# A change to a kernel

A Trainium2 kernel in Tile. Each change is traced through the code before it is run; then its result is given, and at the end why.

## The inputs

From the reference program:

~~~python
D_MODEL = 1024
BATCH = 1
SEQ = 1024
DEPTH = 2
N_MIXERS = 4
ROPE_THETA = 500000.0
Q_BLOCK = 128
LN_EPS = 1e-5
RMS_EPS = 1e-6
MAX_POS_OFFSET = 4096
DIFF_HEADS = 8
DIFF_HEAD_DIM = 64
FOX_HEADS = 16
FOX_HEAD_DIM = 64
MLA_HEADS = 16
MLA_NOPE = 64
MLA_ROPE = 32
MLA_V = 64
MLA_Q_RANK = 384
MLA_KV_RANK = 256
MOBA_HEADS = 16
MOBA_HEAD_DIM = 64
MOBA_BLOCK = 256
MOBA_TOPK = 3
MOBA_Q_CHUNK = 32
PARTIAL_ROT = 64 // 4
D_FF = 2816
CONV_WIDTH = 3
DEEPNORM_ALPHA = (2 * DEPTH) ** 0.25
DEEPNORM_BETA = (8 * DEPTH) ** -0.25
kernel_name = 'hybrid_interleaved_diff_fox_mla_moba_convffn'
~~~

The reference program's inputs, by name, type and shape:

~~~text
x: float32 [1, 1024, 1024]
positions: int32 [1, 1024]
diff_w_qkv: float32 [1, 1024, 3072]
diff_lambda_q1: float32 [1, 64]
diff_lambda_k1: float32 [1, 64]
diff_lambda_q2: float32 [1, 64]
diff_lambda_k2: float32 [1, 64]
diff_subln_g: float32 [1, 128]
diff_w_o: float32 [1, 1024, 1024]
fox_w_in: float32 [1, 1024, 3088]
fox_b_f: float32 [1, 16]
fox_w_o: float32 [1, 1024, 1024]
mla_w_down: float32 [0, 1024, 672]
mla_q_norm_g: float32 [0, 384]
mla_kv_norm_g: float32 [0, 256]
mla_w_uq: float32 [0, 384, 1536]
mla_w_ukv: float32 [0, 256, 2048]
mla_w_o: float32 [0, 1024, 1024]
moba_w_qkv: float32 [0, 1024, 3072]
moba_w_o: float32 [0, 1024, 1024]
ffn_w_in: float32 [2, 1024, 5632]
ffn_conv_w: float32 [2, 3, 2816]
ffn_conv_b: float32 [2, 2816]
ffn_w_out: float32 [2, 2816, 1024]
ln1_g: float32 [2, 1024]
ln1_b: float32 [2, 1024]
ln2_g: float32 [2, 1024]
ln2_b: float32 [2, 1024]
~~~

## The kernel

This version passes the check below. Parts that the changes do not touch are left out, as marked.

~~~python
import math
from contextlib import ExitStack
from functools import partial
import numpy as np
import concourse.bass as bass
from concourse import mybir
F32 = mybir.dt.float32
F32R = mybir.dt.float32r
BF16 = mybir.dt.bfloat16
I32 = mybir.dt.int32
AF = mybir.ActivationFunctionType
ALU = mybir.AluOpType
AX = mybir.AxisListType
PSUM = bass.MemoryType.PSUM
DRAM = bass.MemoryType.DRAM
P = 128
S = 1024
D = 1024
KT = D // P
NP = 8
FF = 2816
NF = FF // P
DH = 64
ALPHA = math.sqrt(2.0)
LN_EPS = 1e-5
RMS_EPS = 1e-6
LAM_INIT = 0.2
BIG = 3.0e38
ROPE_THETA = 500000.0
AHEAD = 6
EARLY = 8
D_EV, D_ROT, D_CUT, D_TV = 1, 9, 14, 1
LAG, VLAG, W_C = 1, 0, 2
FL = 1
TR = ((0, 1), (2, 3, 4), (5, 6, 7), ())
PIN = 1
D_MV = 2
WARM, EARLY0 = 11, 4
D_RD = 4
PSF, PSN, PN17 = (0,), 3, 0
PN1, PN2, PN3 = 256, 0, 256
PF = (0, 0, 0, 0)
S2, S3 = 1, 0
M7, G4 = 15, 8
ORDER = (0, 2, 1, 3)
T_ST, N_R, N_A = 2, 4, 6
X0_A, X0_B, X1 = 1, 2.5, 12
W_V, FRAC = 1, 0
POOL_SUMS = (1, 2, 5, 6, 7)
class Trunk:
    def __init__(self, ctx, tc, ins, out):
        self.tc, self.nc = tc, tc.nc
        self.i, self.out = ins, out
        pool = lambda **k: ctx.enter_context(tc.tile_pool(**k))
        self.cp = pool(name="const", bufs=1)
        self.xp = pool(name="act", bufs=16)
        self.wp = pool(name="wgt", bufs=3)
        self.qp = pool(name="qkv", bufs=7)
        self.tp = pool(name="tmp", bufs=4)
        self.pp = pool(name="prob", bufs=5)
        self.tt = pool(name="probT", bufs=3)
        self.lp = pool(name="bcast", bufs=2)
        self.sp = pool(name="small", bufs=8)
        self.ps = pool(name="psS", bufs=2, space=PSUM)
        self.pm = pool(name="psM", bufs=4, space=PSUM)
        self.dr = pool(name="scr", bufs=1, space=DRAM)
        self.nid = 0
    def nm(self, s):
        self.nid += 1
        return f"{s}_{self.nid}"
    def small(self, w=1, tag="sm", bufs=8):
        return self.sp.tile([P, w], F32, tag=f"{tag}{w}", name=self.nm(tag), bufs=bufs)
    def tmp(self, dt=F32, pool=None, tag="t", **k):
        return (pool or self.tp).tile([P, 1024], dt, tag=tag, name=self.nm(tag), **k)
    def split(self, hi, lo, src, scale=None):
        nc = self.nc
        nc.scalar.activation(hi, src, AF.Copy, scale=1.0 if scale is None else scale)
        if scale is None:
            nc.vector.tensor_tensor(lo, src, hi.bitcast(F32), op=ALU.subtract)
        else:
            nc.vector.scalar_tensor_tensor(
                lo, src, scale, hi.bitcast(F32), op0=ALU.mult, op1=ALU.subtract)
    def mm3(self, out, wh, wl, xh, xl, start, stop, onto=False):
        mm = partial(self.nc.tensor.matmul, skip_group_check=onto)
        mm(out, wh, xh, start=start, stop=False)
        mm(out, wh, xl, start=False, stop=False)
        mm(out, wl, xh, start=False, stop=stop)
    def weight(self, src):
        return self.cut(self.fetch(src))
    def fetch(self, src):
        st = self.wp.tile([P, 1024], F32, tag="wst", name=self.nm("wst"), bufs=2)
        self.nc.sync.dma_start(st, src)
        return st
    def cut(self, st, alt=None):
        if alt:
            wh, wl = alt
        else:
            wh = self.wp.tile([P, 1024], F32R, tag="wh", name=self.nm("wh"))
            wl = self.wp.tile([P, 1024], F32R, tag="wl", name=self.nm("wl"))
        self.split(wh, wl, st)
        return wh, wl
    def consts(self):
        nc, cp, i = self.nc, self.cp, self.i
        self.ident = cp.tile([P, P], F32, name="ident")
        nc.sync.dma_start(self.ident, i["ident"])
        mask = self.spare()[:, :P]
        nc.sync.dma_start(mask, i["mask"])
        self.mask = cp.tile([P, 1024], BF16, name="mask")
        nc.gpsimd.memset(self.mask[:, :1024 - P], 0.0)
        nc.vector.tensor_scalar(self.mask[:, 1024 - P:], mask, -1.0, None, op0=ALU.mult)
        self.qz = [[cp.tile([P, P], F32R, name=f"qz{h}{b}") for b in range(2)] for h in range(2)]
        for h in range(2):
            for t in self.qz[h]:
                nc.gpsimd.memset(t[64 - 64 * h:128 - 64 * h, :].bitcast(F32), 0.0)
        self.nz = [0, 0]
        self.ones = cp.tile([P, P], F32, name="ones")
        nc.vector.memset(self.ones, 1.0)
        self.cw, self.cb = [], []
        for l in range(2):
            cw = cp.tile([P, NF, 3], F32, name=f"cw{l}")
            cb = cp.tile([P, NF], F32, name=f"cb{l}")
            nc.sync.dma_start(cw, i["cw"][l])
            nc.sync.dma_start(cb, i["cb"][l])
            self.cw.append(cw)
            self.cb.append(cb)
        self.eps_rms = cp.tile([P, 1], F32, name="eps_rms")
        nc.vector.memset(self.eps_rms, RMS_EPS)
        self.eps_ln = cp.tile([P, 1], F32, name="eps_ln")
        nc.vector.memset(self.eps_ln, LN_EPS)
        self.gsub = cp.tile([P, 1], F32, name="gsub")
        nc.sync.dma_start(self.gsub, i["subln"])
        nc.vector.tensor_scalar(self.gsub, self.gsub, (1.0 - LAM_INIT) * -0.5 / P, None, op0=ALU.mult)
    def lam(self):
        nc = self.nc
        lv = self.spare()[:, :4 * DH].rearrange("p (a d) -> p a d", a=4)
        nc.sync.dma_start(lv, self.i["lam"].broadcast_to([P, 4, DH]))
        d = self.cp.tile([P, 2], F32, name="lamd")
        for j in range(2):
            nc.vector.tensor_tensor(lv[:, 2 * j], lv[:, 2 * j], lv[:, 2 * j + 1], op=ALU.mult)
            nc.vector.tensor_reduce(d[:, j:j + 1], lv[:, 2 * j], axis=AX.X, op=ALU.add)
        nc.scalar.activation(d, d, AF.Exp)
        self.nlam = self.cp.tile([P, 1], F32, name="nlam")
        nc.vector.tensor_tensor(self.nlam, d[:, 1:2], d[:, 0:1], op=ALU.subtract)
        nc.vector.tensor_scalar(self.nlam, self.nlam, -LAM_INIT, None, op0=ALU.add)
    def spare(self, dt=F32):
        return self.qp.tile([P, 1024], dt, tag="q1", name=self.nm("sp"))
    def rope_angles(self):
        nc, q = self.nc, self.nc.gpsimd
        rot = self.rot = self.cp.tile([P, 2], F32, name="rot")
        nc.scalar.dma_start(rot, self.i["rot"])
        pos = self.spare(I32)[:, :P]
        nc.scalar.dma_start(pos, self.i["pos"])
        a = self.spare()
        self.angles = [a[:, j * P:j * P + P] for j in range(4)]
        self.tab = a[:, 2 * P:4 * P]
        return pos
# ... lines 157 to 175 left out
    def rope_tables(self):
# ... lines 177 to 181 left out
        tab = self.lp.tile([P, 1024], F32, tag="lg", name="rope")
        turns = tab.rearrange("p (k s j) -> p s k j", s=2, j=P)
        self.cos, self.sin = turns[:, 0], turns[:, 1]
        dr = self.dr.tile([64, 1024], F32, name="rope")
# ... lines 186 to 193 left out
    def exp_table(self):
        nc = self.nc
        with self.tc.tile_critical():
            nc.scalar.preload_act_table_set("natural_log_exp_and_others")
            for t in self.angles[2:]:
                nc.scalar.copy(t[:, :1], t[:, :1])
    def xtile(self, which):
        return self.xp.tile([P, 512], F32R, tag=which, name=self.nm(which))
    def load_x(self, c, kts=range(0, KT, 2)):
        for kt in kts:
            st = self.tmp(pool=self.pp, tag="p")
            self.nc.sync.dma_start(
                st.rearrange("p (k n) -> p k n", k=2),
                self.i["xT"][:, kt:kt + 2, c * 512:c * 512 + 512])
            for j in range(2):
                h, l = self.xtile("xh"), self.xtile("xl")
                self.split(h, l, st[:, j * 512:j * 512 + 512])
                self.xh[kt + j, c], self.xl[kt + j, c] = h, l
    def dense_steps(self, ps, wh, wl, c, m=P):
        for kt in range(KT):
            self.mm3(ps, wh[:, kt * m:kt * m + m], wl[:, kt * m:kt * m + m],
                     self.xh[kt, c], self.xl[kt, c], kt == 0, kt == KT - 1)
            yield
    def dense(self, *a):
        for _ in self.dense_steps(*a):
            pass
    def mbank(self):
        return self.pm.tile([P, 512], F32, tag="m", name=self.nm("m"))
    def sbank(self):
        return self.ps.tile([P, 1024], F32, tag="s", name=self.nm("s"))
    def qtile(self, par):
        return self.qp.tile([P, 1024], F32R, tag=f"q{par}", name=self.nm("q"))
    def split_q(self, par, src, lo, scale, sl):
        x, y = par
        self.split(x[:, sl], lo, src, scale)
        return x[:, sl], y[:, sl], lo
    def move_q(self, x, y, lo, l):
        dma = lambda d, s: self.nc.sync.dma_start(d.bitcast(F32), s.bitcast(F32))
        if l == 0:
            dma(y[64:128], x[64:128])
            dma(x[64:128], lo[0:64])
            dma(y[0:64], lo[64:128])
        else:
            dma(y[0:64], x[64:128])
            dma(x[64:128], lo[0:64])
            dma(y[64:128], lo[64:128])
    def split_k(self, par, src, sl):
        a, b, lo = [t[:, sl] for t in par[:3]]
        self.split(a, lo, src)
        return (a, b, lo, par[3][:, sl] if len(par) > 3 else None)
    def move_k(self, a, b, lo, lo1):
        dma = lambda d, s: self.nc.sync.dma_start(d.bitcast(F32), s.bitcast(F32))
        dma(b[0:64], a[64:128])
        dma(b[64:128], a[64:128])
        dma(a[64:128], a[0:64])
        if lo1 is not None:
            dma(lo1[0:64], lo[64:128])
    def after(self, n, fn, *args):
        self.queue.append([n, partial(fn, *args)])
    def later(self, fn, *args):
        if self.fill is None:
            fn(*args)
        else:
            self.after(D_MV, fn, *args)
    def step(self):
        next(self.fill, None)
        self.pulse()
    def pulse(self):
        for e in self.queue:
            e[0] -= 1
        due = [e for e in self.queue if e[0] <= 0]
        self.queue = [e for e in self.queue if e[0] > 0]
        for e in due:
            e[1]()
    def ahead(self, i):
        if i < len(self.slabs):
            self.stage[i] = self.fetch(self.slabs[i])
    def ready(self, i):
        if i < len(self.slabs):
            self.w[i] = self.cut(self.stage.pop(i))
    def first_loads(self, pos):
        nc = self.nc
        st = [self.wp.tile([P, 1024], F32, tag="wst", name=self.nm("wst"), bufs=2) for _ in range(2)]
        for s in range(2):
            self.w[s] = [self.wp.tile([P, 1024], F32R, tag=t, name=self.nm(t)) for t in ("wh", "wl")]
# ... lines 279 to 289 left out
    def warm(self):
        nc = self.nc
        w = self.spare(BF16)[:, :512]
        nc.vector.memset(w, 0.0)
        ps = self.mbank()
        for _ in range(WARM):
            nc.tensor.matmul(ps, w[:, :P], w, start=True, stop=True)
# ... lines 297 to 379 left out
    def result(self, l, s, c, ps, dst, t):
        sl = slice(c * 512, c * 512 + 512)
        if dst is not None:
            self.nc.scalar.activation(dst[:, sl], ps, AF.Copy, scale=-DH ** -0.5 if s == 0 else 1.0)
        elif s == 0:
            lo = self.tp.tile([P, 512], F32R, tag="sq", name=self.nm("ql"), bufs=1)
            self.later(self.move_q, *self.split_q(t[:2], ps, lo, -DH ** -0.5, sl), l)
        else:
            self.later(self.move_k, *self.split_k((*t[2:5], t[7]), ps, sl))
    def halves(self, dst, t, c):
        sl = slice(c * 512, c * 512 + 512)
        q, k = dst[0][:, sl], dst[1][:, sl]
        self.later(self.move_q, *self.split_q(t[:2], q, q.bitcast(F32R), None, sl), 0)
        self.later(self.move_k, *self.split_k(t[2:5], k, sl))
    def gather(self, dst, r, c, other=None):
        if "t" not in r:
            r["t"] = self.tmp()
        t = r["t"][:, c * 512:c * 512 + 512]
        for j, x in enumerate(dst[:2]):
            q = other if other and j else self.nc.sync
            for h in range(2):
                rows = 64 * j + 32 * h
                n = slice(c * 512 + h * 256, c * 512 + h * 256 + 256)
                q.dma_start(t[rows:rows + 32, :256], x[48:80, n])
                for y in range(2):
                    q.dma_start(t[rows + y:rows + 32:2, 256:], x[49 - y:80:2, n])
    def turn(self, dst, r, c):
        nc = self.nc
        t = r["t"][:, c * 512:c * 512 + 512]
        r1, r2 = [x.rearrange("p (k j) -> p k j", j=P) for x in (t[:, :256], t[:, 256:])]
        cs = slice(2 * c, 2 * c + 2)
        nc.vector.tensor_tensor(r2, r2, self.sin[:, cs], op=ALU.mult)
        nc.vector.tensor_tensor(r1, r1, self.cos[:, cs], op=ALU.mult)
        nc.vector.tensor_tensor(r2, r2, r1, op=ALU.add)
        for j, x in enumerate(dst[:2]):
            for h in range(2):
                rows = 64 * j + 32 * h
                nc.sync.dma_start(x[48:80, c * 512 + h * 256:c * 512 + h * 256 + 256], t[rows:rows + 32, 256:])
    def turn_v(self, l, g, vf, va, vb, wait=False):
        tb = self.mbank()
        for j in range(4):
            self.nc.tensor.transpose(tb[:, j * P:j * P + P],
                                     vf[:, (4 * g + j) * P:(4 * g + j + 1) * P], self.ident)
        if wait:
            self.after(D_TV, self.cut_v, l, g, tb, va, vb)
        else:
            self.cut_v(l, g, tb, va, vb)
    def cut_v(self, l, g, tb, va, vb):
        if l == 0:
            self.split(va[:, g * 512:g * 512 + 512], vb[:, g * 512:g * 512 + 512], tb)
        else:
            t3 = tb.rearrange("p (k d) -> p k d", k=4)
            v3 = [t.rearrange("p (k d) -> p k d", k=8)[:, 4 * g:4 * g + 4] for t in (va, vb)]
            for h in range(2):
                self.split(v3[h][:, :, 64 * h:64 * h + 64],
                           v3[h][:, :, 64 - 64 * h:128 - 64 * h], t3[:, :, 64 * h:64 * h + 64])
    def scores(self, q, kd, kl, h, qt, l):
# ... lines 437 to 444 left out
        for c in range((ln + 511) // 512):
            ks = slice(c * 512, min(ln, c * 512 + 512))
            nc.tensor.matmul(sb[:, ks], q[:, qt * P:qt * P + P], kd[:, ks], start=True, stop=False)
            nc.tensor.matmul(sb[:, ks], qz[:m], kl[:m, ks], start=False, stop=True)
        return sb, ln
    def top(self, sb, ln):
        mn = self.small(tag="nm")
        self.nc.vector.tensor_tensor_reduce(sb[:, :ln], sb[:, :ln], self.mask[:, 1024 - ln:], 1.0, BIG,
                                            ALU.add, ALU.min, mn)
        return mn
    def groups(self, p):
        return ((0, 4), (4, 8)) if p < NP - 1 else ((0, 4), (4, 6), (6, 8))
    def diff_jobs(self, p, t):
        jobs = []
        for q0, q1 in self.groups(p):
            pts = []
            for qt in range(q0, q1):
                pr = {}
                jobs += [(qt, partial(self.diff_scores, p, t, qt, j, pr, pts)) for j in range(2)]
            jobs[-1] += (Values(self, 0, p, q0, q1, pts, t),)
        return jobs
    def ptile(self, l, p, h, qt):
        if l == 0:
            src = "tttp" "pppt" if p == NP - 1 else "hlpp" "pppp"
        elif p < NP - 1:
            src = ("hlpp" "pptp", "pthl" "pptp")[h]
        else:
            src = ("ttpp" "pptp", "ttpp" "tptp")[h]
        k = src[qt]
        if k in "hl":
            return self.tmp(pool=self.wp, tag="w" + k)
        return self.tmp() if k == "t" else self.tmp(pool=self.pp, tag="p")
    def diff_scores(self, p, t, qt, j, pr, pts):
# ... lines 478 to 480 left out
        yield
        pt = self.tmp(pool=self.wp, tag="wst", bufs=2) if j else self.ptile(0, p, 0, qt)
        nc.scalar.activation(pt[:, :ln], sb[:, :ln], AF.Exp, bias=mn, scale=-1.0, accum_out=lsum)
        yield
        rs = self.small(tag="rs")
        nc.vector.reciprocal(rs, lsum)
        if j == 0:
            nc.vector.tensor_scalar(pt[:, :ln], pt[:, :ln], rs, None, op0=ALU.mult)
            pr["p"] = pt
        else:
            p0 = pr["p"][:, :ln]
            nc.vector.tensor_tensor(rs, rs, self.nlam, op=ALU.mult)
            nc.vector.scalar_tensor_tensor(p0, pt[:, :ln], rs, p0, op0=ALU.mult, op1=ALU.add)
            pts.append(pr["p"])
        yield
    def of_tile(self, p):
        if p not in self.ofs:
            self.ofs[p] = self.otile()
        return self.ofs[p]
    def diff_values(self, of, ob, q0, q1):
        nc, w = self.nc, (q1 - q0) * P
        osl = of[:, q0 * P:q1 * P]
        nc.scalar.copy(osl, ob[:, :w])
        rd = self.tp.tile([P, 512], F32, tag="sq", name=self.nm("sq"), bufs=1)[:, :w]
        nc.scalar.activation(rd, osl, AF.Square)
        for _ in range(1 + FL):
            yield
        ms = self.mbank()[:, :w]
        nc.tensor.matmul(ms, self.ones, rd, start=True, stop=True)
        nc.scalar.activation(rd, ms, AF.Ln, scale=1.0 / P, bias=self.eps_rms)
        nc.scalar.activation(rd, rd, AF.Exp, scale=-0.5)
        nc.vector.scalar_tensor_tensor(ms, ms, P * RMS_EPS, rd, op0=ALU.add, op1=ALU.mult)
        nc.vector.scalar_tensor_tensor(osl, osl, self.gsub, rd, op0=ALU.mult, op1=ALU.mult)
        nc.vector.tensor_tensor(ms, ms, rd, op=ALU.mult)
        nc.vector.scalar_tensor_tensor(osl, ms, -3.0 * P, osl, op0=ALU.add, op1=ALU.mult)
    def otile(self):
        return self.tp.tile([P, 1024], F32, tag="of", name=self.nm("of"), bufs=1)
    def gate_logits(self, c):
        nc = self.nc
        if c == 0:
            st = self.tmp()[:, :P]
            nc.sync.dma_start(st, self.i["wf"])
            self.wf = [self.cp.tile([P, 128], F32R, name=f"wf{j}") for j in range(2)]
            self.split(*self.wf, st)
            self.bf = self.cp.tile([16, 1], F32, name="bf")
            nc.sync.dma_start(self.bf, self.i["bf"])
            self.z = self.tmp()
            self.zd = self.dr.tile([16, 1024], F32, name="zd")
            self.tri = self.cp.tile([P, P], F32, name="tri")
# ... lines 530 to 536 left out
    def forget_gates(self):
        nc = self.nc
        nc.sync.dma_start(self.zd, self.z[:16])
        w = self.tmp(pool=self.pp, tag="p")
        z, e, u, l, c = [w[:, j * P:j * P + P] for j in range(5)]
        nc.sync.dma_start(z, self.zd.rearrange("h (b t) -> (h b) t", t=P))
        nc.vector.scalar_tensor_tensor(u, z, -1.0, z, op0=ALU.mult, op1=ALU.max)
        nc.scalar.activation(e, u, AF.Exp, scale=-1.0)
        nc.vector.tensor_scalar(u, e, 2.0, None, op0=ALU.add)
        nc.vector.reciprocal(u, u)
        nc.vector.tensor_tensor(e, e, u, op=ALU.mult)
        nc.vector.tensor_tensor(u, e, e, op=ALU.mult)
        nc.vector.tensor_scalar(l, u, 1.0 / 17, None, op0=ALU.mult)
        for k in (15, 13, 11, 9, 7, 5, 3, 1):
            nc.vector.scalar_tensor_tensor(l, l, 1.0 / k, u if k > 1 else e, op0=ALU.add, op1=ALU.mult)
        nc.vector.tensor_scalar(z, z, 0.0, None, op0=ALU.min)
        nc.vector.scalar_tensor_tensor(l, l, -2.0, z, op0=ALU.mult, op1=ALU.add)
        nc.vector.tensor_tensor_scan(c, self.ones, l, 0.0, op0=ALU.mult, op1=ALU.add)
        self.c, self.cw8 = c, w
    def forget_sums(self):
        nc, c = self.nc, self.c
        tb = self.mbank()
        nc.tensor.matmul(tb[:, 0:1], self.tri, c[:, P - 1:P], start=True, stop=True)
        nc.vector.tensor_scalar(c, c, tb[:, 0:1], None, op0=ALU.add)
        self.cd = self.dr.tile([2, 16, 1024], F32, name="cd")
        w = self.cw8
        hl = [w[:, j * P:j * P + P].bitcast(F32R) for j in (5, 6)]
        self.split(*hl, c)
        for j in range(2):
            nc.sync.dma_start(self.cd[j].rearrange("h (b t) -> (h b) t", t=P), hl[j].bitcast(F32))
    def load_c(self, p, t):
        for h in range(2):
            self.nc.sync.dma_start(t[(4, 7)[h]][64:66, :].bitcast(F32), self.cd[:, 2 * p + h, :])
    def fox_jobs(self, p, t):
        jobs = []
        for q0, q1 in self.groups(p):
            for h in range(2):
                pts = []
                jobs += [(qt, partial(self.fox_scores, p, h, t, qt, pts)) for qt in range(q0, q1)]
                jobs[-1] += (Values(self, 1, p, q0, q1, pts, t, h),)
        return jobs
    def fox_scores(self, p, h, t, qt, pts):
# ... lines 579 to 581 left out
        yield
        pt = self.ptile(1, p, h, qt)
        nc.scalar.activation(pt[:, :ln], sb[:, :ln], AF.Exp, bias=mn, scale=-1.0, accum_out=lsum)
        yield
        rs = self.small(tag="rs")
        nc.vector.reciprocal(rs, lsum)
        nc.vector.tensor_scalar(pt[:, :ln], pt[:, :ln], rs, None, op0=ALU.mult)
        pts.append(pt)
        yield
    def fox_values(self, of, ob, q0, q1, h):
        r, w = 64 * h, (q1 - q0) * P
        osl = of[r:r + 64, q0 * P:q1 * P]
        self.nc.scalar.copy(osl, ob[64 - r:128 - r, :w])
        yield
        self.nc.vector.tensor_tensor(osl, ob[r:r + 64, :w], osl, op=ALU.add)
    def attention(self, l):
        nc = self.nc
        self.od = self.dr.tile([NP, P, 1024], F32, name=f"od{l}")
        tiles = lambda p: [self.qtile((p + l) % 2) for _ in range(7)] + (
            [self.lp.tile([P, 1024], F32R, tag="lg", name=self.nm("kl"))] if l else [])
        self.slabs = [self.i[f"w{l}"][s * NP + p] for p in range(NP) for s in range(3)]
        self.slabs += [self.i[f"wo{l}"][k] for k in range(8)]
        self.w, self.stage, self.queue = {}, {}, []
# ... lines 605 to 611 left out
        self.first_pair(l, cur) if l else self.first_pair_rotary(cur)
        live, values = [], []
        for p in range(NP):
            nxt = tiles(p + 1) if p < NP - 1 else None
            if nxt is not None:
                self.fill, n = self.project(l, p + 1, nxt), 48
            else:
# ... lines 619 to 628 left out
            def steps(goal):
                nonlocal done
                while done < min(goal - 0.5, n):
                    self.step()
                    done += 1
            for job in jobs:
                live, values = self.tick(live, values, job)
                w = job[0] + 1 + W_C - (W_V * self.coming(values) if l == 0 else 0)
                acc += w
                goal = base + (n - base) * acc / total
                steps(done + (goal - done) * FRAC)
                values = self.tock(values)
                steps(goal)
            while done < n:
# ... lines 643 to 646 left out
        self.fill, n = self.out_late(l), 12
        while live or values:
            live, values = self.tick(live, values, None)
            values = self.tock(values)
            for _ in range(min(n, T_ST)):
                self.step()
                n -= 1
        for _ in range(n):
            self.step()
        self.load_o(7, self.ofs[NP - 1])
        for _ in self.fill:
            self.pulse()
    def tick(self, live, values, job):
        ready = []
        if job is not None:
            g = job[1]()
            next(g)
            live = live + [[g, 0, job[2] if len(job) > 2 else None]]
        for v in values:
            v.products()
        for v in values:
            v.evacuate()
        keep = []
        for e in live:
            e[1] += 1
            if e[1] == 1 + LAG:
                next(e[0])
            elif e[1] == 2 + LAG:
                next(e[0])
            if e[1] == 2 + LAG + VLAG:
                if e[2] is not None:
                    ready.append(e[2])
            else:
                keep.append(e)
        return keep, values + ready
    def coming(self, values):
        n = sum(v.left() for v in values)
        return min(n, 1 if values and values[0].l == 0 else 2)
    def tock(self, values):
        n = 1 if values and values[0].l == 0 else 2
        for v in values:
            n -= v.turn(n)
        for v in values:
            v.finish()
        return [v for v in values if not v.over]
    def accumulate(self, acc, ps, alpha):
        if alpha is None:
            self.nc.vector.tensor_tensor(acc, ps, acc, op=ALU.add)
        else:
            self.nc.vector.scalar_tensor_tensor(acc, acc, alpha, ps, op0=ALU.mult, op1=ALU.add)
    def fetch_o(self, l, k):
        t = self.lp.tile([P, 1024], F32, tag="lg", name=self.nm("og")) if l == 0 and k < 2 else self.tmp()
        self.nc.sync.dma_start(t, self.od[k])
        self.og[k] = t
    def load_o(self, k, src=None, cs=(0, 1)):
        src = self.og[k] if src is None else src
        for c in cs:
            self.oh[k, c], self.ol[k, c] = self.xtile("xh"), self.xtile("xl")
            self.split(self.oh[k, c], self.ol[k, c], src[:, c * 512:c * 512 + 512])
    def o_lhs(self, k, tt):
        ts = slice(tt % 4 * P, tt % 4 * P + P)
        return self.oh[k, tt // 4][:, ts], self.ol[k, tt // 4][:, ts]
    def acc_tiles(self, l, src):
        acc = []
        for tt in range(8):
            a = self.qp.tile([P, 1024], F32, tag=f"q{self.own}", name=self.nm("acc")) if tt < 7 else \
                self.tmp(pool=self.pp, tag="p")
            self.nc.sync.dma_start(a, src[tt])
            acc.append(a)
        return acc
    def accumulate(self, tt, n, ps, alpha, norm=None):
        a = self.acc[tt][:, n * 512:n * 512 + 512]
        self.nc.vector.scalar_tensor_tensor(
            a, a, alpha, ps, op0=ALU.mult, op1=ALU.add,
            **({} if norm is None else {"accum_out": norm.sums[:, tt, n:n + 1]}))
    def out_mm(self, ps, k, tt, n, first, last):
        wh, wl = self.w[24 + k]
        ns = slice(n * 512, n * 512 + 512)
        self.mm3(ps, *self.o_lhs(k, tt), wh[:, ns], wl[:, ns], k == first, k == last)
    def out_ahead(self, l, c):
        if c == 0:
            self.oh, self.ol, self.og = {}, {}, {}
            self.fetch_o(l, 0)
            self.after(8, self.load_o, 0, None, (0,))
        else:
            self.ahead(25)
            self.after(3, self.load_o, 0, None, (1,))
            self.after(4, self.fetch_o, l, 1)
            self.after(6, self.ready, 25)
            self.after(8, self.load_o, 1)
# ... lines 737 to 761 left out
    def out_late(self, l):
# ... lines 763 to 768 left out
        def finished(tt, n, ps):
            self.after(1, self.accumulate, tt, n, ps, 1.0, norm)
            if n:
                st = []
                self.after(2, lambda: st.append(norm.stats(tt)))
                self.after(N_R, lambda: norm.root(st[0]))
                self.after(N_A, lambda: norm.apply(st[0], tt))
        for k in range(4, 7):
# ... lines 777 to 779 left out
            if k == 4:
                self.w[31] = self.cut(self.stage.pop(31), [
                    self.tt.tile([P, 1024], F32R, tag="pt", name=self.nm("wa")) for _ in range(2)])
        for (tt, n), ps in bank.items():
# ... lines 784 to 786 left out
        for tt in range(2, 8):
# ... lines 788 to 799 left out
        self.w.clear()
    def transposes(self, acc, c, kts=range(KT), pair=False):
        for kt in kts:
            tb = self.sbank()[:, :512] if pair else self.mbank()
            for j in range(4):
                self.nc.tensor.transpose(tb[:, j * P:j * P + P],
                                         acc[4 * c + j][:, kt * P:kt * P + P], self.ident)
            h, l = self.xtile("xh"), self.xtile("xl")
            self.split(h, l, tb)
            self.xh[kt, c], self.xl[kt, c] = h, l
    def turned(self, kt, c):
        tb = self.mbank()
        for j in range(4):
            self.nc.tensor.transpose(tb[:, j * P:j * P + P],
                                     self.acc[4 * c + j][:, kt * P:kt * P + P], self.ident)
        return tb
    def x_first(self, kt):
        tb = self.turned(kt, 0)
        if kt % 2 == 0:
            self.xf[kt] = self.tmp(pool=self.pp, tag="p")
        self.nc.scalar.copy(self.x_raw(kt), tb)
        self.x_split(1 + kt // 4, kt % 4, tb)
    def x_raw(self, kt):
        return self.xf[kt - kt % 2][:, kt % 2 * 512:kt % 2 * 512 + 512]
# ... lines 824 to 827 left out
        def t1(i):
            if i % 2 == 0:
                sums.append(self.tmp())
            sub(s1(i), self.turned(i, 1), self.x_raw(i))
            self.x_split(5, i, s1(i))
        def t2(i):
            tb = self.turned(i + 4, 1)
            sub(s1(i), tb, s1(i))
            self.x_split(3, i, tb)
        def t3(i):
            sub(self.x_raw(i), s1(i), self.x_raw(i))
            self.x_split(7, i, self.x_raw(i))
        def t4(i):
            sub(self.x_raw(i + 4), self.x_raw(i + 4), s1(i))
            self.x_split(4, i, self.x_raw(i + 4))
# ... lines 843 to 848 left out
    def x_split(self, m, i, src):
        if m in (1, 3, 5, 7):
            h, l = self.xtile("xh"), self.xtile("xl")
        else:
            par = self.own if m == 6 or (m == 4 and i < 3) else 1 - self.own
            hl = self.qtile(par)
            h, l = hl[:, :512], hl[:, 512:]
        self.split(h, l, src)
        self.x[m, i] = h, l
    def up_operand(self, g, u, m):
        lo, hi = slice(0, 512), slice(512, 1024)
        tt = self.nc.vector.tensor_tensor
# ... lines 861 to 870 left out
        hl = self.wp.tile([P, 1024], F32R, tag="wh" if self.flip else "wl", name=self.nm("wo"))
        self.split(hl[:, :512], hl[:, 512:], src)
        return hl
    def up_steps(self, l, acc):
# ... lines 875 to 882 left out
        def make(f, m):
            d = st.setdefault(f, {})
            if m == 1:
                d["wg"] = self.tmp(pool=self.tt, tag="pt") if f == 2 else \
                    self.wp.tile([P, 1024], F32, tag="wst", name=self.nm("wg"), bufs=2)
                nc.sync.dma_start(d["wg"], self.i["wi"][l, f])
            elif m == 5:
                d["wu"] = self.tmp()
                nc.sync.dma_start(d["wu"], self.i["wi"][l, NF + f])
            d[m, "w"] = self.up_operand(d["wg"], d.get("wu"), m)
# ... lines 893 to 910 left out
        def take(f, m):
# ... lines 912 to 914 left out
            if m == 1:
                d["g"] = self.qp.tile([P, 1024], F32, tag=f"q{1 - self.own}", name=self.nm("sg")) \
# ... lines 917 to 924 left out
        def takes(f, m):
            if f == 2 and m in (1, 2):
                return
            take(f, m)
            if (f, m) == (1, 4):
                take(2, 1)
            elif (f, m) == (2, 5):
                take(2, 2)
            if m == 4 and f > 1:
                self.gated(l, f, st.pop(f))
            elif f == 2 and m in (6, 3):
                self.gated(l, m == 3, st.pop(m == 3))
        return [([partial(make, *x)], partial(product, *x), partial(takes, *x)) for x in seq]
    def ffn(self, l):
        return Ffn(self, self.up_steps(l, self.acc), *self.down_steps(l))
# ... lines 940 to 958 left out
        last = f > NF - 3
        e = (self.tmp() if last else g)[:, :512]
        nc.vector.tensor_tensor(e, t[:, :512], t[:, 512:], op=ALU.add)
        def adds():
            for out, x in ((self.ad[k][:, 512:], t[:, 512:]), (self.sd["6"][k], t[:, 512:]), (self.sd["3"][k], e)):
                nc.gpsimd.dma_start(out, x, accum_op=ALU.add)
# ... lines 965 to 971 left out
    def down_steps(self, l):
        nc = self.nc
        H = NF // 2
# ... lines 975 to 981 left out
        last = {outs[m]: m for m in seq}
        at = {}
        def when(i, fn, *args):
            at.setdefault(i, []).append(partial(fn, *args))
# ... lines 986 to 988 left out
        def strip(name, dt=F32):
            nonlocal n_h
            n_h += 1
            return self.xp.tile([P, 512], dt, tag=("xl", "xh")[n_h % 2], name=self.nm(name))
        def load_a(m, k):
            a[m, k] = strip("ha")
            nc.sync.dma_start(a[m, k], self.sd[str(m)][k] if m in (3, 6, 7) else
                              self.ad[k + (0 if m in (1, 5) else H)][:, lo if m < 3 else hi])
        def load_b(n, k):
            def load(t, r):
                b[r, k] = t
                nc.sync.dma_start(t, w[(r // 10 - 1) * H + k][:, lo if r % 10 == 1 else hi])
            if n < 0 and k % 2 == 0:
                self.pair = self.wp.tile([P, 1024], F32, tag="wst", name=self.nm("wb"), bufs=2) if k % 4 else \
                    self.tmp(pool=self.tt, tag="pt")
            for r in ((11,), (12, 22), (22, 12), (21,), (21,))[n]:
                load(self.pair[:, k % 2 * 512:k % 2 * 512 + 512] if n < 0 else strip("wb"), r)
        def sub(dst, x, y):
            nc.vector.tensor_tensor(dst, x, y, op=ALU.subtract)
            return dst
        def minus(dst, x, y):
            nc.vector.scalar_tensor_tensor(dst, x, -1.0, y, op0=ALU.mult, op1=ALU.subtract)
            return dst
        def weights(m, k):
            if m == 5:
                return sub(b[12, k], b[11, k], b[12, k])
            if m == 6:
                return minus(b[11, k], b[12, k], b[22, k])
            if m == 7:
                return sub(b[12, k], b[22, k], b[12, k])
            if m == 4:
                return minus(b[21, k], b[21, k], b[11, k])
            return b[{1: 11, 2: 21, 3: 22}[m], k]
        ops = {}
        n_a = 0
        def make(m, k):
# ... lines 1025 to 1027 left out
            else:
                self.flip = not self.flip
                bt = self.wp.tile([P, 1024], F32R, tag="wh" if self.flip else "wl", name=self.nm("wo"))
                j = n_a % 6
                n_a += 1
                at = self.qtile(1 - self.own) if j == 0 else \
                    self.tp.tile([P, 1024], F32R, tag="of", name=self.nm("oa"), bufs=1) if j == 1 else \
                    self.pp.tile([P, 1024], F32R, tag="p", name=self.nm("oa"))
# ... lines 1036 to 1061 left out
        def drain(m, j):
            r, c = outs[m]
            t = acc[4 * r + j][:, c * 512:c * 512 + 512]
            nc.vector.scalar_tensor_tensor(
                t, t, ALPHA if first[r, c] == m else 1.0, banks[m][j], op0=ALU.mult, op1=ALU.subtract,
                **({"accum_out": self.norm2.sums[:, 4 * r + j, c:c + 1]} if last[r, c] == m else {}))
            if m == 4:
                st.append(self.norm2.stats(4 + j))
# ... lines 1070 to 1080 left out
        LEAD, G = 10, 2
        steps, start = [], 0
        for n, ms in enumerate(passes):
            g = G4 if n == 3 else G
            groups = [(k,) for k in range(H - g)] + [tuple(range(H - g, H))]
            for ks in groups:
                for j, m in enumerate(ms):
                    mk = [(m, k) for k in ks] if n in (0, 3) else \
                        [(x, k) for k in ks for x in ms[::-1]] if j == 0 else []
                    steps.append(([partial(make, *x) for x in mk], partial(product, m, ks),
                                  partial(drain, m, 3) if ks[-1] == H - 1 and m != 4 else None))
            for k in range(H):
                i = start + (min(len(ms) * k, len(ms) * len(groups) - 1) - LEAD if n < 3 else k - 10)
                for m in ms:
                    when(i, load_a, m, k)
                when(i, load_b, n, k)
# ... lines 1097 to 1099 left out
        def load_acc(tt):
            acc.append(self.qp.tile([P, 1024], F32, tag=f"q{self.own}", name=self.nm("acc")) if tt < 7 else
                       self.tmp(pool=self.pp, tag="p"))
            self.acc = acc
        def half(tt, c):
            cs = slice(c * 512, c * 512 + 512)
            nc.sync.dma_start(acc[tt][:, cs], self.hs[tt][:, cs])
        for tt in range(8):
# ... lines 1108 to 1110 left out
        def norm():
            self.norm2 = Norm(self, acc, "ln2", l)
# ... lines 1113 to 1117 left out
        for tt in range(4):
# ... lines 1119 to 1122 left out
    def run(self):
        dram = lambda n, k: self.dr.tile([k, P, 1024], F32, name=n)
        self.hd, self.hs = dram("hd", 8), dram("hs", 8)
        self.ad = [self.dr.tile([P, 1024], F32, name=f"ad{f}") for f in range(NF)]
        self.sd = {r: [self.dr.tile([P, 512], F32, name=f"sd{r}{k}") for k in range(NF // 2)] for r in "673"}
        self.resid = self.i["x"].rearrange("(t p) d -> t p d", p=P)
        for l in range(2):
            self.own = (NP + l) % 2
            self.attention(l)
            self.ff.run()
            self.resid = self.hd
class Values:
    def __init__(self, k, l, p, q0, q1, pts, t, h=0):
        self.k, self.l, self.p, self.pts, self.h = k, l, p, pts, h
        self.q0, self.q1, self.per = q0, q1, 4 // (q1 - q0)
        self.last = q1 == 8 and h == l
        self.v = t[5 + h:6 + h] if l else t[5:7]
        self.kp, self.tb, self.hl, self.ob, self.end, self.over = 0, [], [], None, None, False
    def left(self):
        return -((self.kp - self.q1) // self.per)
    def turn(self, n):
        m = 0
        while m < n and self.kp < self.q1:
            self.turn_one()
            m += 1
        return m
    def turn_one(self):
        k, nc = self.k, self.k.nc
        tb, w, parts = k.mbank(), 0, []
        for kt in range(self.kp, self.kp + self.per):
            first = max(self.q0, kt)
            parts.append((kt, w, (first - self.q0) * P))
            for q in range(first, self.q1):
                nc.tensor.transpose(tb[:, w:w + P], self.pts[q - self.q0][:, kt * P:kt * P + P], k.ident)
                w += P
        self.tb.append((tb, w, parts))
        self.kp += self.per
    def evacuate(self):
        k = self.k
        for tb, w, parts in self.tb:
            hl = k.tt.tile([P, 1024], F32R, tag="pt", name=k.nm("pt"))
            k.split(hl[:, :w], hl[:, 512:512 + w], tb[:, :w])
            self.hl.append((hl, parts))
        self.tb = []
    def products(self):
        k, mm, width = self.k, self.k.nc.tensor.matmul, (self.q1 - self.q0) * P
        if self.hl and self.ob is None:
            self.ob = k.mbank()
        for hl, parts in self.hl:
            for kt, col, q in parts:
                n = width - q
                o, vs = self.ob[:, q:width], slice(kt * P, kt * P + P)
                h, l = hl[:, col:col + n], hl[:, 512 + col:512 + col + n]
                first, last = kt == 0, kt == self.q1 - 1
                if self.l == 0:
                    k.mm3(o, self.v[0][:, vs], self.v[1][:, vs], h, l, first, last)
                else:
                    mm(o, self.v[0][:, vs], h, start=first, stop=False)
                    mm(o, self.v[0][:, vs], l, start=False, stop=last)
                if last:
                    a = k.of_tile(self.p), self.ob, self.q0, self.q1
                    self.end = k.diff_values(*a) if self.l == 0 else k.fox_values(*a, self.h)
                    self.ob = None
        self.hl = []
    def finish(self):
        if self.end is not None and next(self.end, True):
            self.over = True
            if self.last and self.p < NP - 1:
                self.k.nc.sync.dma_start(self.k.od[self.p], self.k.ofs.pop(self.p))
class Ffn:
    def __init__(self, k, up, down, at):
        self.k, self.steps, self.at, self.up = k, up + down, at, len(up)
        self.makes, self.first, self.made = [], [], 0
        for mk, _, _ in self.steps:
            self.first.append(len(self.makes))
            self.makes += mk
    def make(self, n):
        while self.made < min(len(self.makes), n):
            self.made += 1
            self.makes[self.made - 1]()
    def run(self):
        self.k.x_second()
        last = None
        for i, (_, run, after) in enumerate(self.steps):
            for fn in self.at.get(i - self.up, ()):
# ... lines 1208 to 1212 left out
            run()
            if last is not None:
                last()
            last = after
        if last is not None:
            last()
class Norm:
    def __init__(self, k, acc, which, l):
        self.k, self.acc, self.which, self.l = k, acc, which, l
        nc = k.nc
        self.sums = k.sp.tile([P, 8, 2], F32, tag="sums", name=k.nm("sums"), bufs=2)
        self.g, self.b = [k.lp.tile([P, 1024], F32, tag="lg", name=k.nm("lg")) for _ in range(2)]
        nc.sync.dma_start(self.g, k.i[f"{which}_g"][l:l + 1].broadcast_to([P, 1024]))
        nc.sync.dma_start(self.b, k.i[f"{which}_b"][l:l + 1].broadcast_to([P, 1024]))
        nc.scalar.activation(self.g, self.g, AF.Copy, scale=-0.5)
        self.final = which == "ln2" and l == 1
    def norm(self, tt):
        st = self.stats(tt)
        self.root(st)
        self.apply(st, tt)
    def tiles(self, t0, n=1):
        k = self.k
        return (t0, [k.small(tag="nm") for _ in range(n)],
                *[k.small(n, f"n{j}", 4 if n == 1 else 1) for j in range(3)])
    def stats(self, tt, st=None):
        k, nc = self.k, self.k.nc
        st = self.tiles(tt) if st is None else st
        j = tt - st[0]
        nm, v = st[1][j], st[2][:, j:j + 1]
        nc.vector.tensor_scalar(nm, self.sums[:, tt, 0:1], self.sums[:, tt, 1:2], -1.0 / D,
                                op0=ALU.add, op1=ALU.mult)
        junk = k.tp.tile([P, 1024], BF16, tag="sq", name=k.nm("junk"), bufs=1)
        nc.scalar.activation(junk, self.acc[tt], AF.Square, bias=nm, accum_out=v)
        return st
    def root(self, st):
        nc, (_, _, v, y, t) = self.k.nc, st
        nc.scalar.activation(y, v, AF.Ln, scale=1.0 / D, bias=self.k.eps_ln)
        nc.scalar.activation(y, y, AF.Exp, scale=-0.5)
        nc.vector.tensor_scalar(v, v, 1.0 / D, LN_EPS, op0=ALU.mult, op1=ALU.add)
        if v.shape[1] == 1:
            nc.vector.scalar_tensor_tensor(t, y, v, y, op0=ALU.mult, op1=ALU.mult)
        else:
            nc.vector.tensor_tensor(t, y, y, op=ALU.mult)
            nc.vector.tensor_tensor(t, t, v, op=ALU.mult)
        nc.vector.scalar_tensor_tensor(y, t, -3.0, y, op0=ALU.add, op1=ALU.mult)
    def apply(self, st, tt):
# ... lines 1259 to 1262 left out
        nm, y, t = st[1][tt - st[0]], st[3][:, j], st[4][:, j]
        n = (PN1 if tt < 7 else PN17) if self.which == "ln1" else PN2 if tt < 4 else PF[tt - 4] if self.final else PN3
        h0, h1 = slice(0, n), slice(n, 1024)
        if n:
            nc.vector.tensor_tensor(t, nm, y, op=ALU.mult)
            nc.scalar.activation(a[:, h0], a[:, h0], AF.Identity, scale=y, bias=t)
            nc.gpsimd.tensor_tensor(a[:, h0], a[:, h0], self.g[:, h0], op=ALU.mult)
        u = k.tmp(pool=k.tt, tag="pt") if self.final and tt > 3 else a
        nc.vector.scalar_tensor_tensor(u[:, h1], a[:, h1], nm, self.g[:, h1], op0=ALU.add, op1=ALU.mult)
        if n:
            nc.gpsimd.tensor_tensor(a[:, h0], a[:, h0], self.b[:, h0], op=ALU.add)
        parts = (slice(0, 512), slice(512, 1024)) if self.final and tt == 7 else (h1,)
        for ns in parts:
            nc.vector.scalar_tensor_tensor(a[:, ns], u[:, ns], y, self.b[:, ns], op0=ALU.mult, op1=ALU.add)
            if self.final:
                nc.sync.dma_start(dst[:, ns], a[:, ns])
        if not self.final or n:
            ns = h0 if self.final else slice(0, 1024)
            nc.sync.dma_start(dst[:, ns], a[:, ns])
def _layout(inputs):
# ... lines 1283 to 1285 left out
    pair = np.concatenate([head[0], 64 + head[1]])
    cols = (np.arange(NP)[:, None] * P + pair[None, :]).reshape(-1)
    def slabs(w):
        k, n = w.shape
        return np.ascontiguousarray(
            w.reshape(KT, P, n // P, P).transpose(2, 1, 0, 3).reshape(n // P, P, KT * P))
# ... lines 1292 to 1326 left out
def kernel(**inputs):
# ... lines 1328 to 1332 left out
    aps = {k: nc.dram_tensor(f"in_{k}", v.shape, mybir.dt.from_np(v.dtype), kind="ExternalInput").ap()
           for k, v in arrays.items()}
    out = nc.dram_tensor("out", (S, D), F32, kind="ExternalOutput").ap()
# ... lines 1336 to 1341 left out
~~~

## The check

Each version is built for the chip and then run in the instruction-level simulator with its race detector on. The run must end, and the outputs must be finite and agree with the reference within bounds. A version can fail by a data race, a semaphore race, a deadlock, NaN or inf, wrong values, a read of memory that it has not written, or a refusal by the build. The simulator fills memory that was never written with NaN and refuses most reads of bytes that still belong to an earlier tile. Tile gives a tile its slot at its first write; tiles of one tag take their slots in the order in which the code first writes them, while other ready work may be reordered; a deadlock over slots is found when the kernel is built. The race detector takes semaphore waits and drains, with what follows from them, as order. Queue order serves between TensorE's matmuls and transposes, except in the row-tile case below; on another engine it does not order a compute instruction's write after an earlier compute instruction's read, whatever the distance. It also counts as data races, when nothing orders them, two engines on one PSUM bank and 32-partition quadrant, reads included; two matmuls from different row tiles of one tiling mode into one bank and quadrant; and two Pool instructions in which different Q7 cores both read or both write the same 16 partitions, the cores being counted from each operand's start partition. A wait on an engine's compute instruction covers its earlier compute instructions. Most reads of SBUF or PSUM bytes last written under another tensor's name are refused, padding included.

## Change 1, to the kernel above

~~~diff
--- before.py
+++ after.py
@@ -113,8 +113,8 @@
             for t in self.qz[h]:
                 nc.gpsimd.memset(t[64 - 64 * h:128 - 64 * h, :].bitcast(F32), 0.0)
         self.nz = [0, 0]
-        self.ones = cp.tile([P, P], F32, name="ones")
-        nc.vector.memset(self.ones, 1.0)
+        self.ones = cp.tile([P, P], F32R, name="ones")
+        nc.vector.memset(self.ones.bitcast(F32), 1.0)
         self.cw, self.cb = [], []
         for l in range(2):
             cw = cp.tile([P, NF, 3], F32, name=f"cw{l}")
@@ -497,21 +497,33 @@
         if p not in self.ofs:
             self.ofs[p] = self.otile()
         return self.ofs[p]
-    def diff_values(self, of, ob, q0, q1):
+    def diff_values(self, of, ob, q0, q1, p):
         nc, w = self.nc, (q1 - q0) * P
         osl = of[:, q0 * P:q1 * P]
         nc.scalar.copy(osl, ob[:, :w])
-        rd = self.tp.tile([P, 512], F32, tag="sq", name=self.nm("sq"), bufs=1)[:, :w]
-        nc.scalar.activation(rd, osl, AF.Square)
+        last = p == NP - 1
+        if last:
+            sq = self.tt.tile([P, 1024], F32, tag="pt", name=self.nm("sq"))
+        else:
+            hl, sq = [self.lp.tile([P, 1024], d, tag="lg", name=self.nm("sq")) for d in (F32R, F32)]
+            h, l = hl[:, :w], hl[:, 512:512 + w]
+        rd, sq = sq[:, :w], sq[:, 512:512 + w]
+        nc.scalar.activation(sq, osl, AF.Square)
+        if not last:
+            self.split(h, l, sq)
         for _ in range(1 + FL):
             yield
         ms = self.mbank()[:, :w]
-        nc.tensor.matmul(ms, self.ones, rd, start=True, stop=True)
+        if last:
+            nc.tensor.matmul(ms, self.ones.bitcast(F32), sq, start=True, stop=True)
+        else:
+            nc.tensor.matmul(ms, self.ones, h, start=True, stop=False)
+            nc.tensor.matmul(ms, self.ones, l, start=False, stop=True)
         nc.scalar.activation(rd, ms, AF.Ln, scale=1.0 / P, bias=self.eps_rms)
         nc.scalar.activation(rd, rd, AF.Exp, scale=-0.5)
-        nc.vector.scalar_tensor_tensor(ms, ms, P * RMS_EPS, rd, op0=ALU.add, op1=ALU.mult)
+        nc.scalar.activation(sq, rd, AF.Square)
         nc.vector.scalar_tensor_tensor(osl, osl, self.gsub, rd, op0=ALU.mult, op1=ALU.mult)
-        nc.vector.tensor_tensor(ms, ms, rd, op=ALU.mult)
+        nc.vector.scalar_tensor_tensor(ms, ms, P * RMS_EPS, sq, op0=ALU.add, op1=ALU.mult)
         nc.vector.scalar_tensor_tensor(osl, ms, -3.0 * P, osl, op0=ALU.add, op1=ALU.mult)
     def otile(self):
         return self.tp.tile([P, 1024], F32, tag="of", name=self.nm("of"), bufs=1)
@@ -551,7 +563,7 @@
             nc.vector.scalar_tensor_tensor(l, l, 1.0 / k, u if k > 1 else e, op0=ALU.add, op1=ALU.mult)
         nc.vector.tensor_scalar(z, z, 0.0, None, op0=ALU.min)
         nc.vector.scalar_tensor_tensor(l, l, -2.0, z, op0=ALU.mult, op1=ALU.add)
-        nc.vector.tensor_tensor_scan(c, self.ones, l, 0.0, op0=ALU.mult, op1=ALU.add)
+        nc.vector.tensor_tensor_scan(c, self.ones.bitcast(F32), l, 0.0, op0=ALU.mult, op1=ALU.add)
         self.c, self.cw8 = c, w
     def forget_sums(self):
         nc, c = self.nc, self.c
@@ -665,7 +677,8 @@
         for v in values:
             v.products()
         for v in values:
-            v.evacuate()
+            if v.l == 0:
+                v.evacuate()
         keep = []
         for e in live:
             e[1] += 1
@@ -686,6 +699,9 @@
         n = 1 if values and values[0].l == 0 else 2
         for v in values:
             n -= v.turn(n)
+        for v in values:
+            if v.l:
+                v.evacuate()
         for v in values:
             v.finish()
         return [v for v in values if not v.over]
@@ -1181,7 +1197,7 @@
                     mm(o, self.v[0][:, vs], l, start=False, stop=last)
                 if last:
                     a = k.of_tile(self.p), self.ob, self.q0, self.q1
-                    self.end = k.diff_values(*a) if self.l == 0 else k.fox_values(*a, self.h)
+                    self.end = k.diff_values(*a, self.p) if self.l == 0 else k.fox_values(*a, self.h)
                     self.ob = None
         self.hl = []
     def finish(self):
~~~

### Trace

**Step 1. The diff, hunk by hunk.**
- consts: `self.ones` becomes F32R, [128,128], and its memset goes through `.bitcast(F32)`.
- `diff_values` gains `p`. The `sq` tile of pool `tmp` (bufs=1) goes away. For p = 7 one `pt` tile of pool `tt` replaces it. For p = 0..6 two `lg` tiles of pool `bcast` replace it, `hl` in F32R and `sq` in F32, each [128,1024].
- The sum matmul becomes two F32R matmuls for p < 7 and stays one F32 matmul for p = 7. ScalarE now makes the square of `rd` into `sq`, and the last vector operations change order and operands.
- `forget_gates`: the scan reads `self.ones.bitcast(F32)`.
- `tick`/`tock`: for l = 1 `evacuate` moves from `tick` to after `turn` in `tock`. Tags touched are `pt` and `m`.
- `products` passes `self.p`.

**Step 2. `ones`.** Does the bitcast leave any reader without data? `nc.vector.memset(self.ones.bitcast(F32), 1.0)` writes all 128 columns before any use, under the same tile. The same form fills parts of `qz`. The value 1.0 is exact in any rounding. The scan and the p = 7 matmul read it as F32, and the p < 7 matmuls read it as F32R beside F32R `h` and `l`. Operand types agree in each instruction. Closed by the memset line.

**Step 3. Arithmetic of the new tail.** `rd` is columns 0..w-1 and `sq` is columns 512..512+w-1 of one tile, with w = 512 or 256, so they are disjoint. `ms` holds the sum of squares. The old form computed ((ms + P*eps)*rd)*rd. The new form computes (ms + P*eps)*(rd*rd), equal up to rounding. `gsub` still multiplies `osl` by `rd`, and the final line is unchanged. In `scalar_tensor_tensor(ms, ms, ..., sq, ...)` only `ms` is in PSUM among the inputs, and the output is fp32, so the Trainium skill's PSUM page allows it: one PSUM tensor input for VectorE and a 4-byte write. `split(h, l, sq)` writes `h` and `l` completely before the matmuls. The two matmuls use start on the first and stop on the second, in one bank that they own. Values hold.

**Step 4. `lg` slots in layer 0.** `self.lp = pool(name="bcast", bufs=2)`, so `lg` has two slots. Who holds them while layer 0 runs? `rope_tables` has `tab = self.lp.tile([P, 1024], F32, tag="lg", name="rope")`, and then `turns = tab.rearrange(...)` and `self.cos, self.sin = turns[:, 0], turns[:, 1]`. These are views of the tile, not copies. `turn` reads them: `nc.vector.tensor_tensor(r2, r2, self.sin[:, cs], op=ALU.mult)` and likewise `self.cos`. `attention` starts layer 0 with `first_pair_rotary(cur)` and projects pair p+1 during pair p by `self.project(l, p + 1, nxt)`. The body of `project` is left out, but every pair's q and k need the rotation, and `turn` with its per-pair `r` and half `c` is the printed code for it. The rope tile therefore stays in use until pair 7 is rotated, which is written during p = 6.

One `lg` slot is left for p = 0..6. The printed `fetch_o` takes `lg` in layer 0 only for k < 2 at the end of the layer, which fits that count.

**Step 5. First trip, p = 0, group (0, 4), w = 512.** After the last product, `diff_values` runs `copy(osl, ob)` and then `activation(sq, osl, AF.Square)`. That is the first write of the `sq` tile, which takes the second `lg` slot. Next, `split(h, l, sq)` has its first instruction write `h`, the first write of `hl`, which needs another `lg` slot. Slots: rope in one, `sq` in the other. Can `sq` be freed first? No. It is read by `split` itself (source) and later written through `rd`, and those come after `hl` exists. Can rope be freed first? Its release waits for all its accessors, through the `turn` of pair 7.

**Step 6. Could the turns of pairs 2..7 run ahead while this waits?** Question: does any later rotation depend on p = 0 finishing? `tiles(p)` takes seven `qtile((p + l) % 2)` of pool `qkv` with bufs=7 per tag. Pairs 0, 2, 4 and 6 share q0; pairs 1, 3, 5 and 7 share q1. Pair 3's tiles need pair 1's released, that is after pair 1's products, whose `ob` is drained by `copy(osl, ob)` into `of`. `otile` has bufs=1, so pair 1's `of` waits for pair 0's to be stored by `dma_start(self.k.od[self.p], self.k.ofs.pop(self.p))`. That store needs the last lines of pair 0's `diff_values`, which need `rd`, which needs `ms`, which needs `h` and `l`. So pair 1's `ob` bank also stays occupied.

The cycle: `hl` waits for rope; rope waits for pair 7's turn; the later projections wait for q slots, `m` banks and shared `t` tiles held by pairs 0 and 1; these wait for pair 0's `of`; that waits for `hl`. Reordering ready work does not break it, because the rotation of pair 7 needs its projection results, and those share four `m` banks and four `t` tiles with work stuck behind. Exactly which of these stops first depends on left-out lines, but the `q`/`of` chain alone suffices.

**Step 7. Middle and last trips.** Group (4, 8) of p = 0 and pairs 1..6 ask for two slots again. For p = 7 the code uses one `pt` tile of three. Evacuations use the other two and free them at their products, until `out_late` takes two `pt` tiles for slab 31, so that branch likely closes.

**Step 8. `evacuate` moved for l = 1.** In `tock`, `turn` makes at most two `tb` banks and `evacuate` clears `self.tb` at once, so two `pt` tiles are written. `products` in the next `tick` reads them before the next `tock`. With `pt` bufs=3, a third or fourth waits only on matmuls written before it. If `out_late` holds two `pt` tiles for slab 31, one remains, and each `hl` waits on the previous one's matmuls, which need nothing of the later one. Closed by `self.hl = []` after the products of that tick. `tb` is read by ScalarE and then by VectorE in the same chain as before.

**Step 9. Weighing.** Values, operand types and the moved evacuation hold. The demand for two `lg` slots beside the resident rope tile is met on pair 0 already and does not depend on schedule. The one reservation is the left-out body of `project`, where the turns are called. The forecast is a slot deadlock found when the kernel is built.

Verdict before the run: it deadlocks (chance of passing: 7 in 100).

### Result

The version deadlocked.

~~~text
DeadlockException: Deadlock detected!
Tile sq_187_1038 (needed by I-1041, InstActivation from kernel.py::77) is waiting for a slot of tag 'lg' of pool 'bcast' (bufs=2); all of that tag's slots are held by rope_262, sq_188_1039.
Tile p_264_1329 (needed by I-1330, InstActivation from kernel.py::483) is waiting for a slot of tag 'p' of pool 'prob' (bufs=5); all of that tag's slots are held by p_143_827, p_160_901, p_176_990, p_194_1082, p_248_1264.
Tile s_266_1341 (needed by I-1342, InstMatmult from kernel.py::447) is waiting for a slot of tag 's' of pool 'psS' (bufs=2); all of that tag's slots are held by s_252_1282, s_259_1313.
Tile wh_300_1506 (needed by I-1508, InstActivation from kernel.py::77) is waiting for a slot of tag 'wh' of pool 'wgt' (bufs=3); all of that tag's slots are held by wh_177_998, wh_216_1143, wh_226_1181.
If the tiles on a line above must be live at the same time, raise bufs= for their tag or give some of them another tag.
  line 1352, in kernel: with tile.TileContext(nc) as tc:
~~~

## Trying a fix

Steps 4 and 5 found it. The message's `lg` line has `rope_262` and `sq_188_1039` in both slots, while `sq_187_1038` is `hl`, first written by `split`'s activation, I-1041. A repair must need only one `lg` slot per trip.

~~~diff
--- before.py
+++ after.py
@@ -505,8 +505,10 @@
         if last:
             sq = self.tt.tile([P, 1024], F32, tag="pt", name=self.nm("sq"))
-        else:
-            hl, sq = [self.lp.tile([P, 1024], d, tag="lg", name=self.nm("sq")) for d in (F32R, F32)]
+            rd, sq = sq[:, :w], sq[:, 512:512 + w]
+        else:
+            hl = self.lp.tile([P, 1024], F32R, tag="lg", name=self.nm("hl"))
             h, l = hl[:, :w], hl[:, 512:512 + w]
-        rd, sq = sq[:, :w], sq[:, 512:512 + w]
+            sq = self.tp.tile([P, 512], F32, tag="sq", name=self.nm("sq"), bufs=1)[:, :w]
+            rd = h.bitcast(F32)
         nc.scalar.activation(sq, osl, AF.Square)
         if not last:
~~~

`hl` takes the one `lg` slot beside rope, and `sq` returns to the 2 KiB slot that tag `sq` still owns, so space does not grow. `rd` overwrites `h` only after both matmuls, since `Ln` reads their `ms`. The risk is the order of pair 6's last `hl` against the two `lg` tiles of `fetch_o`, and the `pt` count at p = 7. Each waits on work written earlier, so passing is likely. Chance of passing: 83 in 100.

The patched version was refused by the build.

~~~text
DOES NOT COMPILE: [INTERNAL_ERROR] [NCC_INLA001] Unhandled exception with message: === BIR verification failed ===
Reason: Instruction output is consumed by FP32r matmult I-1113 but is not rounded to FP32r
Instruction: I-1115
Opcode: Activation
Instruction Source: (Activation: I-1115)Source Kernel "kernel:"File "kernel.py",line 524
Output index: 0
Argument AP:
Access Pattern: [[1024,128],[1,512]]
Offset: 0
Memory Location: {hl_187_1038}@SB<0,223840>(128x4096)#Internal DebugInfo: <hl_187_1038||[128, 1024]>
[cut]
~~~

### A second try, on top of the first

The slot deadlock is gone: this refusal comes after scheduling. The first patch brought the new fault itself. `rd = h.bitcast(F32)` puts the `Ln` output, I-1115, into `hl_187_1038`, and the matmul I-1113 reads that tile as F32R. The build asks that an activation output in such a tile be rounded to F32R; the access pattern, 512 columns at offset 0, is exactly `h`. The matmul comes before `Ln`, but the refusal goes by the tile. The message is cut after that. `rd` and `sq` can have full F32 columns in a tile that no F32R matmul reads. The `pt` tile that the change uses for p = 7 has both. Taken for every p, it leaves `hl` alone in `lg`, written only by `split`.

~~~diff
--- before.py
+++ after.py
@@ -503,12 +503,9 @@
         nc.scalar.copy(osl, ob[:, :w])
         last = p == NP - 1
-        if last:
-            sq = self.tt.tile([P, 1024], F32, tag="pt", name=self.nm("sq"))
-            rd, sq = sq[:, :w], sq[:, 512:512 + w]
-        else:
+        sq = self.tt.tile([P, 1024], F32, tag="pt", name=self.nm("sq"))
+        rd, sq = sq[:, :w], sq[:, 512:512 + w]
+        if not last:
             hl = self.lp.tile([P, 1024], F32R, tag="lg", name=self.nm("hl"))
             h, l = hl[:, :w], hl[:, 512:512 + w]
-            sq = self.tp.tile([P, 512], F32, tag="sq", name=self.nm("sq"), bufs=1)[:, :w]
-            rd = h.bitcast(F32)
         nc.scalar.activation(sq, osl, AF.Square)
         if not last:
~~~

`hl` now has only the two rounded writes of `split`, and `rd` and `sq` lie in a plain F32 tile. `lg` demand stays at one beside rope, a count the last build scheduled. The new risk is `pt`: one of three slots is held across the yields. The other two serve the next group's evacuations, each freed by products written earlier, so no cycle appears. A further refusal over `ones`, filled through a bitcast, is less likely, since `qz` is filled that way. Chance of passing: 85 in 100.

The patched version passed the check.

The run confirms the patch, which cures both faults for the check; it was not run on a chip. In p < 7, `sq` and `rd` now hold one of three `pt` slots, leaving evacuations two. "A repair must need only one `lg` slot per trip" is too strict: two taken in turn would fit. "The refusal goes by the tile" is unproven: `rd` and `h` also shared bytes. Rounding `rd` instead was not tested.

## Why change 1 failed

Tiles of one tag that are live together need as many slots, and a tile takes its slot at its first write, as the check's text says. The tables reached through `self.cos` and `self.sin` count too. Before the change the square lay in tag `sq` of `self.tp`, outside `lg`.

The second rule comes from the build's refusal: an activation output in columns of a tile that an F32R matmul reads must be rounded to F32R, even if written to that tile after that matmul. Before the change the sum was an F32 matmul.

On a chip. The build stops while the instructions are being ordered, so no program exists and nothing reaches a chip.

The trace in hindsight. Step 5 decided it, and steps 2 and 3 hold for the patched version too.

Step 6 is false in "the `q`/`of` chain alone suffices". The `q` tiles that hold `v` are last read by the matmuls in `products`, which write `self.ob`; the copy into `of` comes afterwards in `diff_values`. So releasing them does not itself need `of`. A further block is needed, such as the order of first writes within `m`, where pair 0's `ms` waits for `h`. The message lists no `q`, `of`, `m` or `t` tile.

Steps 4 and 6 rested on the left-out `project`; the rope tile among the printed holders settles that it was still live.

To carry over. When a change moves temporaries into a tag with few slots, list every tile of that tag that is live at the new first writes, long-lived tables reached through views included, and compare the count with `bufs`.
